# A change to a kernel

A Trainium2 kernel in raw Bass. Each change is traced through the code before it is run; then its result is given, and at the end why.

## The inputs

From the reference program:

~~~python
D_MODEL = 1024
BATCH = 1
SEQ = 256
DEPTH = 2
CHUNK = 64
SB_BLOCK = 128
EPS = 1e-6
GLA_HEADS = 4
GLA_HEAD_K = 64
GLA_HEAD_V = 128
GLA_DK = GLA_HEADS * GLA_HEAD_K
GLA_DV = GLA_HEADS * GLA_HEAD_V
GLA_GATE_RANK = 16
GLA_GATE_NORMALIZER = 16.0
SB_HEADS = 8
SB_HEAD_DIM = 64
SB_D = SB_HEADS * SB_HEAD_DIM
MIX_WIDTH = GLA_DV + SB_D
IN_WIDTH = 2 * GLA_DK + 2 * GLA_DV + GLA_GATE_RANK + 3 * SB_D
CONV_WIDTH = 31
D_FF = -(-8 * D_MODEL // (3 * 256)) * 256
N_EVEN = (DEPTH + 1) // 2
N_ODD = DEPTH // 2
DEPTH_2 = 1
GRID_W = 64
CTX_LEN = 256
MLA_HEADS = 4
MLA_Q_LORA = 256
MLA_KV_LORA = 128
MLA_NOPE = 128
MLA_ROPE = 64
MLA_V = 128
MLA_WIDTH = MLA_HEADS * MLA_V
ROPE_BASE = 10000.0
ATTN_BLOCK = 128
HG_HEADS = 4
HG_K = 128
HG_V = 64
HG_WIDTH = HG_HEADS * HG_V
HG_CHUNK = 64
FN_GROUPS = 4
FN_GROUP_DIM = 64
FN_WIDTH = FN_GROUPS * FN_GROUP_DIM
MIX_WIDTH_2 = MLA_WIDTH + HG_WIDTH + FN_WIDTH
FFN_HIDDEN = -(-8 * D_MODEL // (3 * 256)) * 256
O_CQ = 0
def setup_inputs(seed=0):
    out = dict(first_inputs(seed))
    for name, value in second_inputs(seed + 1).items():
        if name != "x":
            out[name + "_2"] = value
    return out
def setup_inputs(seed=0):
    import zlib
    import numpy as np
    out = dict(_drawn_inputs(seed))
    spreads = {}
    factors = {'hy_sb_q_norm': 4.834,
     'hy_sb_k_norm': 5.265,
     'cv_b_pw1': 5.537,
     'cv_b_dw': 2.832,
     'cv_ln_b': 5.964,
     'cv_b_pw2': 3.645,
     'ctx_2': 3.852,
     'b_mod_2': 2.721,
     'norm1_g_2': 8.0,
     'norm2_g_2': 16.706,
     'q_norm_g_2': 8.0,
     'kv_norm_g_2': 8.0,
     'hg_norm_g_2': 8.0}
    for name, (base, spread) in spreads.items():
        noise = np.random.default_rng([zlib.crc32(name.encode()), seed]).standard_normal(out[name].shape)
        drawn = base * np.exp(spread * noise) if base else spread * noise
        out[name] = __import__('jax').numpy.asarray(drawn.astype(out[name].dtype))
    for name, factor in factors.items():
        out[name] = (out[name] * factor).astype(out[name].dtype)
    return out
~~~

## The kernel

This version passes the check below. Parts that the changes do not touch are left out, as marked.

~~~python
from contextlib import ExitStack
import numpy as np
P = 128
D, T, KT = 1024, 256, 8
FT = 22
BLK = 16
UNIT = BLK * P
SLOTS, RAW_SLOTS = 3, 2
CHUNK = 64
TAPS = 31
EPS = 1e-6
N_IN1, N_OUT, N_PW1, N_IN2 = 12, 4, 8, 11
N_FFN = 33
MODB = 48
LEVELS = (32, 16, 8, 4, 2, 1)
U_IN1 = 0
U_OUT1 = U_IN1 + N_IN1
U_FFN = [U_OUT1 + N_OUT, 0, 0]
U_PW1 = U_FFN[0] + N_FFN
U_PW2 = U_PW1 + N_PW1
# ... lines 21 to 46 left out
def program(nc, A):
# ... lines 48 to 51 left out
    with ExitStack() as ctx:
        sems = {}
        def S(name):
            if name not in sems:
                sems[name] = ctx.enter_context(nc.semaphore(name))
            return sems[name]
        base = -(-nc.sbuf_base // 64) * 64
        def at(name, kib, cols, dt=F32, parts=P):
            return nc.alloc_sbuf_tensor_at(name, [parts, cols], dt, offset=base + int(kib * 1024))
# ... lines 61 to 63 left out
        X = at("X", 64, KT * T)[:, :].rearrange("p (k t) -> p k t", k=KT)
        a_hi = at("a_hi", 72, KT * 2 * T, F32R)[:, :].rearrange("p (k s t) -> p k s t", k=KT, s=2)
        a_lo = at("a_lo", 88, KT * 2 * T, F32R)[:, :].rearrange("p (k s t) -> p k s t", k=KT, s=2)
        SQ = at("SQ", 104, KT * T)[:, :].rearrange("p (k t) -> p k t", k=KT)
# ... lines 68 to 73 stand in the diff
        par = at("par", 133, N_PAR)[:, :]
# ... lines 75 to 80 stand in the diff
        MOD = at("MOD", 206.5625, 96)[:, :].rearrange("p (n c) -> p n c", c=2)
        GSC = at("GSC", 206.9375, 24)[:, :].rearrange("p (n k) -> p n k", k=8)
        def prm(name, i=0, n=1):
            return par[:, PAR[name][0] + i:PAR[name][0] + i + n]
# ... lines 85 to 87 left out
        PS = ctx.enter_context(nc.psum_tensor("PS", [P, 8, 512], F32))[:, :, :]
# ... lines 89 to 111 left out
        SBM = at("SBM", 125, 2 * 768)[:, :].rearrange("p (g e n) -> p g e n", g=2, e=2)
        PE_TILES = (5, 6, 7)
        RING = 24
# ... lines 115 to 120 stand in the diff
        ZF = at("ZF", 156, 4096)[:, :].rearrange("p (d s h t) -> p d s h t", d=2, s=2, h=4)
        XO = at("XO", 172, 10 * T)[:, :].rearrange("p (n t) -> p n t", n=10)
        CKV = at("CKV", 182, 1024)[:, :].rearrange("p (n t) -> p n t", n=2)
# ... lines 124 to 137 left out
        MXS = at("MXS", 130, 32)[:, :]
# ... lines 139 to 168 left out
        def split_hi(act, u, slot, rslot, n):
            act.wait_ge(S(f"raw_loaded{rslot}"), n * 16)
            if not (isinstance(u, int) and u < SLOTS):
                act.wait_ge(S("unit_done"), u - (SLOTS - 1))
            nc.scalar.activation(w_hi[:, slot, :], raw[:, rslot, :], ACT.Copy).then_inc(S("hi_done"), 1)
        def split_lo(dve, u, slot, rslot):
            dve.wait_ge(S("hi_done"), u + 1)
            dve.tensor_tensor(w_lo[:, slot, :], raw[:, rslot, :], w_hi[:, slot, :].bitcast(F32),
                              ALU.subtract).then_inc(S("lo_done"), 1)
# ... lines 178 to 189 left out
        def feature_unit(slot, outs, src, wait_k=None):
            for nb in range(2):
                for k in range(KT):
                    if nb == 0 and wait_k is not None:
                        wait_k(k)
                    H, L = wblk(slot, nb * KT + k)
                    last = split_mm(outs[nb], H, L, a_hi[:, k, src, :], a_lo[:, k, src, :], k == 0, k == KT - 1)
            return last
# ... lines 198 to 206 left out
        NORMS = ["mix0", "ffn0", "mix1", "ffn1", "ctx", "mix2", "ffn2", "final"]
        def norm_src(n):
            return CTX if NORMS[n] == "ctx" else X
        def wait_x(eng, n, j):
            if n == 0:
                eng.wait_ge(S("x_loaded"), 16)
            elif NORMS[n] == "ctx":
# ... lines 214 to 223 stand in the diff
                table(before)
            for j in range(4):
# ... lines 226 to 242 stand in the diff
                else:
# ... lines 244 to 249 stand in the diff
                if k == 0 and n > 0:
                    pe.wait_ge(S("norm_rs"), n)
                i = nc.tensor.matmul(PS[:, 6, 0:T], ones, SQ[:, k, :], start=k == 0, stop=k == KT - 1)
            i.then_inc(S("norm_ss"), 1)
        def norm_dve(dve, n, gain, shift=None, split=True):
            x = norm_src(n)
            dve.wait_ge(S("norm_rs"), n + 1)
            if NORMS[n] == "mix2":
                dve.wait_ge(S("act_lo"), ACT_LO["mix2"])
            for k in range(KT):
                dve.scalar_tensor_tensor(HN[:, k, :], x[:, k, :], gain(k), RS, ALU.mult, ALU.mult)\
                    .then_inc(S("norm_hn"), 1)
            if not split:
                return
            s = 1 if NORMS[n] == "ctx" else 0
            for j in range(4):
                dve.wait_ge(S("norm_hi"), 4 * (n) + j + 1)
                ks = slice(2 * j, 2 * j + 2)
                if shift is None:
                    dve.tensor_tensor(a_lo[:, ks, s, :], HN[:, ks, :], a_hi[:, ks, s, :].bitcast(F32), ALU.subtract)\
                        .then_inc(S("act_lo"), 1)
                else:
                    for k in (2 * j, 2 * j + 1):
                        i = dve.scalar_tensor_tensor(a_lo[:, k, s, :], HN[:, k, :], shift(k),
                                                     a_hi[:, k, s, :].bitcast(F32), ALU.add, ALU.subtract)
                    i.then_inc(S("act_lo"), 1)
        ACT_LO = {"mix0": 0, "o1": 4, "ffn0": 8, "mix1": 12, "cv": 16, "ffn1": 20, "ctx": 24, "mix2": 28, "o2": 32,
                  "ffn2": 36}
        def wait_act(pe, event, k):
            pe.wait_ge(S("act_lo"), ACT_LO[event] + k // 2 + 1)
# ... lines 280 to 284 left out
        def mix_split_dve(dve, m):
            for j in range(4):
                ks = slice(2 * j, 2 * j + 2)
                dve.wait_ge(S("mix_hi"), 4 * m + j + 1)
                dve.tensor_tensor(a_lo[:, ks, 0, :], MIX[:, ks, :], a_hi[:, ks, 0, :].bitcast(F32), ALU.subtract)\
                    .then_inc(S("act_lo"), 1)
        def out_units_pe(pe, u0, event, update):
            for j in range(N_OUT):
                u = u0 + j
                pe.wait_ge(S("lo_done"), u + 1)
                if j >= 2:
                    pe.wait_ge(S("x_updated"), 4 * update + j - 1)
                outs = [PS[:, 4 + j % 2, nb * T:(nb + 1) * T] for nb in range(2)]
# ... lines 298 to 304 stand in the diff
            for b in range(4):
                nc.tensor.matmul(PS[:, b, :], zero[:, 0:P], zero, start=True, stop=True)
# ... lines 307 to 315 stand in the diff
                for kk in range(2):
                    pe.wait_ge(S("h_lo_done"), (j + f * PAIRS) * 2 + kk + 1)
                    for nb in range(KT):
                        H, L = wblk(slot, kk * KT + nb)
# ... lines 320 to 326 stand in the diff
                    for q in range(3):
                        u = i * 6 + (u0 + 2 + 3 * r + q)
# ... lines 329 to 342 stand in the diff
                hi(act, u0 + q + 2)
                evac(u0 + q, q, 0, 0)
            def turn(i):
                for r in range(2):
                    for q in range(3):
                        v = u0 + 2 + 3 * r + q
                        w = v + 2
                        if not (isinstance(i, int) and i * 6 + w >= UNITS):
                            split_hi(act, i * 6 + w, w % SLOTS, w % RAW_SLOTS, i * 3 + (w // RAW_SLOTS + 1))
                        if q < 2:
                            evac(i * 6 + v, q, (1 + r) % 2, i * 2 + (1 + r))
            turns = (PAIRS - 1) // 2
            with act.Fori(0, turns - 1) as i:
# ... lines 356 to 368 stand in the diff
            for q in range(2):
                lo(dve, u0 + q + 2)
                evac(u0 + q, q, 0, 0)
            def turn(i):
                for r in range(2):
                    for q in range(3):
                        v = u0 + 2 + 3 * r + q
                        w = v + 2
                        if not (isinstance(i, int) and i * 6 + w >= UNITS):
                            split_lo(dve, i * 6 + w, w % SLOTS, w % RAW_SLOTS)
                        if q < 2:
                            evac(i * 6 + v, q, (1 + r) % 2, i * 2 + (1 + r))
            turns = (PAIRS - 1) // 2
            with dve.Fori(0, turns - 1) as i:
                turn(i)
            turn(turns - 1)
            lo(dve, u0 + N_FFN + 1)
            dve.wait_ge(S("unit_done"), u0 + N_FFN)
            for j in range(4):
                if gate is None:
# ... lines 389 to 405 stand in the diff
        @block.sync
        def _(sp):
            sp.dma_start(X.rearrange("p k t -> p (k t)"), A["xT"]).then_inc(S("x_loaded"), 16)
            for u in range(RAW_SLOTS):
                sp.dma_start(raw[:, u, :], raw_ap(u)).then_inc(S(f"raw_loaded{u}"), 16)
            with sp.Fori(0, UNITS // RAW_SLOTS - 1) as i:
                for s in range(RAW_SLOTS):
# ... lines 413 to 432 stand in the diff
            pe.wait_ge(S("par_loaded"), 16)
            for k in range(KT):
                pe.wait_ge(S("norm_hn"), k + 1)
                i = nc.tensor.matmul(PS[0:16, 3, 0:T], par[:, PAR["wglr"][0] + 16 * k:PAR["wglr"][0] + 16 * k + 16],
                                     HN[:, k, :], start=k == 0, stop=k == KT - 1)
            i.then_inc(S("glr_mm"), 1)
            def in1(u):
                pe.wait_ge(S("lo_done"), u + 1)
                if u == 0:
                    pe.wait_ge(S("act_lo"), 4)
                if u >= 2:
                    pe.wait_ge(S(f"proj{u % 2}_copied"), u // 2)
                outs = [PS[:, 4 + u % 2, t * T:(t + 1) * T] for t in range(2)]
# ... lines 446 to 449 left out
                last.then_inc(S("unit_done"), 1)
            def qk_ss(j):
                pe.wait_ge(S("qk_sq"), j + 1)
                if j == 0:
                    pe.wait_ge(S("norm_rs"), 1)
# ... lines 455 to 544 left out
                i.then_inc(S("sb_o"), 1)
            sb_z(0)
            sb_z(1)
# ... lines 548 to 573 stand in the diff
                    n = i_ * TAPS + j
                    pe.wait_ge(S("diag_built"), n + 1)
                    nc.tensor.matmul(PS[:, i_, 0:T], DG[:, n % RING, :], CU[:, k, j:j + T], start=j == 0,
                                     stop=j == TAPS - 1).then_inc(S("diag_used"), 1)
            for k in range(KT):
                if k in PE_TILES:
                    pe.wait_ge(S("cv_pe_done"), PE_TILES.index(k) + 1)
                elif k in (0, 2):
# ... lines 582 to 596 stand in the diff
            for j in range(5):
                u = U_IN2 + j
                pe.wait_ge(S("lo_done"), u + 1)
                if j >= 2:
                    pe.wait_ge(S("in2_read"), j - 1)
                if j == 0:
                    pe.wait_ge(S("act_lo"), ACT_LO["mix2"] + 4)
                b = 2 * (j % 2)
                feature_unit(u % SLOTS, [PS[:, b + nb, :].rearrange("p (s t) -> p s t", s=2) for nb in range(2)],
                             slice(0, 2)).then_inc(S("unit_done"), 1)
            pe.wait_ge(S("lo_done"), U_IN2 + 6)
            pe.wait_ge(S("in2_read"), 4)
            token_unit((U_IN2 + 5) % SLOTS, [(s, t, PS[:, 2 + s, t * T:(t + 1) * T]) for s in range(2)
                                             for t in range(2)]).then_inc(S("unit_done"), 1)
            for j in range(5):
# ... lines 612 to 615 left out
                feature_unit(u % SLOTS, [PS[:, 4 + j % 2, nb * T:(nb + 1) * T] for nb in range(2)], 0)\
                    .then_inc(S("unit_done"), 1)
# ... lines 618 to 773 left out
        def _(act):
# ... lines 775 to 804 left out
            for a in range(2):
                i = nc.scalar.activation(GE[:, a * T:(a + 1) * T], PS[:, 3, a * T:(a + 1) * T], ACT.Abs,
                                         bias=prm("bgate", a))
# ... lines 808 to 814 left out
            nc.scalar.activation(DEC, CUM.rearrange("p (m c) -> p m c", c=CHUNK)[:, :, CHUNK - 1], ACT.Exp,
                                 scale=1.0 / 16).then_inc(S("gla_exp"), 1)
# ... lines 817 to 830 left out
            nc.scalar.activation(OG, banks(2, 4), ACT.Copy, scale=CHUNK ** -0.5).then_inc(S("og_done"), 1)
            act.wait_ge(S("og_done"), 1)
            nc.scalar.activation(OR, OG, ACT.Square).then_inc(S("og_sq"), 1)
# ... lines 834 to 838 left out
            nc.scalar.activation(OR, banks(0, 2), ACT.Ln, scale=1.0 / P, bias=prm_eps).then_inc(S("og_rs"), 1)
            act.wait_ge(S("og_rs"), 1)
            nc.scalar.activation(OR, OR, ACT.Exp, scale=-0.5).then_inc(S("og_rs"), 1)
# ... lines 842 to 845 left out
            def sb_log(g):
# ... lines 847 to 853 left out
                nc.scalar.activation(l, l, ACT.Exp, scale=-1.0).then_inc(S("sb_a"), 1)
                act.wait_ge(S("sb_a"), 3 * g + 2)
                nc.scalar.activation(l, l, ACT.Ln, bias=1.0).then_inc(S("sb_a"), 1)
            def sb_weights(g):
                act.wait_ge(S("sb_lz2"), g + 1)
                nc.scalar.activation(SBZ[:, g % 3], SBZ[:, g % 3], ACT.Exp).then_inc(S("sb_exp"), 1)
            def sb_store(g):
                act.wait_ge(S("sb_o"), g + 1)
                nc.scalar.activation(MIX[:, 4 + g, :], PS[:, 6, 0:T], ACT.Copy).then_inc(S("sb_o_read"), 1)
# ... lines 863 to 878 left out
                    act.wait_ge(S("sb_o_read"), 2 * (j - 1))
            mix_split_act(act, 0, mix1_ready)
# ... lines 881 to 889 stand in the diff
                    act.wait_ge(S("diag_used"), n - RING + 1)
                nc.scalar.activation(DG[:, n % RING, :], ident, ACT.Copy, scale=prm("wdw", k * TAPS + j))\
# ... lines 892 to 901 stand in the diff
            i_ = 0
            for n in range(RING, RING + len(PE_TILES) * TAPS):
                if n < len(PE_TILES) * TAPS:
                    diagonal(n)
                if n - RING + 1 == TAPS * (i_ + 1):
                    act.wait_ge(S("diag_used"), TAPS * (i_ + 1))
                    k = PE_TILES[i_]
                    nc.scalar.activation(HN[:, k, :], PS[:, i_, 0:T], ACT.Identity, bias=prm("bdw", k))\
# ... lines 910 to 913 left out
            nc.scalar.activation(MU, PS[:, 6, 0:T], ACT.Copy, scale=1.0 / D).then_inc(S("ln_mu"), 1)
# ... lines 915 to 919 left out
            nc.scalar.activation(RS, PS[:, 6, T:2 * T], ACT.Ln, scale=1.0 / D, bias=prm_eps).then_inc(S("ln_a"), 1)
            act.wait_ge(S("ln_a"), 1)
            nc.scalar.activation(RS, RS, ACT.Exp, scale=-0.5).then_inc(S("ln_a"), 1)
            table(SILU)
            for j in range(4):
                for k in (2 * j, 2 * j + 1):
                    act.wait_ge(S("ln_n"), k + 1)
                    i = nc.scalar.activation(SQ[:, k, :], HN[:, k, :], ACT.Silu, bias=prm("lnb", k))
                i.then_inc(S("ln_silu"), 1)
                act.wait_ge(S("ln_silu"), j + 1)
                nc.scalar.activation(a_hi[:, 2 * j:2 * j + 2, 0, :], SQ[:, 2 * j:2 * j + 2, :], ACT.Copy)\
# ... lines 931 to 938 stand in the diff
            norm_act(act, 5, lambda k: MOD[:, k, 0:1])
            for j in range(N_IN2):
                u = U_IN2 + j
                hi(act, u + 2)
                act.wait_ge(S("unit_done"), u + 1)
                if j == 0:
                    nc.scalar.activation(CKV, PS[:, 0:2, :], ACT.Copy).then_inc(S("in2_read"), 1)
# ... lines 946 to 954 left out
                else:
                    b = 4 + (j - 6) % 2
                    nc.scalar.activation(XO[:, 2 * (j - 6):2 * (j - 6) + 2, :].rearrange("p a n -> p (a n)"),
                                         PS[:, b, :], ACT.Copy).then_inc(S("in2_read"), 1)
            act.wait_ge(S("fn_mm"), 1)
            nc.scalar.activation(FC, banks(0, 2), ACT.Copy).then_inc(S("fc_done"), 1)
# ... lines 961 to 965 left out
            nc.scalar.activation(SQ2[:, 512:1024], CKV[:, 0, :], ACT.Square).then_inc(S("ml_sq"), 1)
# ... lines 967 to 975 left out
            nc.scalar.activation(RS2[:, 512:1024], RS2[:, 512:1024], ACT.Exp, scale=-0.5).then_inc(S("ml_rs"), 1)
            act.wait_ge(S("ml_q"), 1)
            nc.scalar.activation(QP, PS[:, 2, :], ACT.Copy).then_inc(S("ml_q_read"), 1)
            nc.scalar.activation(QN.rearrange("p h t -> p (h t)"), banks(0, 2), ACT.Copy).then_inc(S("ml_q_read"), 1)
            for h in range(4):
                act.wait_ge(S("ml_k"), h + 1)
                nc.scalar.activation(KN[:, h, :], PS[:, (4, 5, 0, 1)[h], :], ACT.Copy).then_inc(S("ml_k_read"), 1)
            for t in range(4):
                act.wait_ge(S("ml_v"), t + 1)
                nc.scalar.activation(VT[:, t, :], PS[:, (2, 4, 5, 0)[t], :], ACT.Copy).then_inc(S("ml_v_read"), 1)
            scale = 192 ** -0.5
            def ml_exp(i):
# ... lines 988 to 992 left out
                nc.scalar.activation(PR[:, i % 2, :], PS[:, (1, 3)[i % 2], :], ACT.Exp, scale=scale,
                                     bias=MXS[:, i:i + 1], accum_out=MXS[:, 8 + i:9 + i]).then_inc(S("ml_exp"), 1)
# ... lines 995 to 1058 left out
        def _(dve):
# ... lines 1060 to 1125 left out
            dve.scalar_tensor_tensor(OG, OG, prm("glan"), OR, ALU.mult, ALU.mult).then_inc(S("r_dve"), 1)
# ... lines 1127 to 1139 left out
            def sb_keep(g):
# ... lines 1141 to 1145 left out
                dve.tensor_scalar(SBK, z, 0.125, 0.0, ALU.mult, ALU.max).then_inc(S("sb_v"), 1)
                dve.wait_ge(S("sb_v"), 3 * g + 1)
                dve.scalar_tensor_tensor(SBK, SBK, -1.0, SBL[:, g % 2], ALU.mult, ALU.subtract).then_inc(S("sb_v"), 1)
# ... lines 1149 to 1151 left out
                dve.tensor_tensor(SBM[:, g % 2], SBK, mb, ALU.mult).then_inc(S("sb_keep"), 1)
                if g == 3:
                    dve.wait_ge(S("sb_o"), 1)
                dve.scalar_tensor_tensor(SBZ[:, g % 3], z, 0.125, SBK, ALU.mult, ALU.add).then_inc(S("sb_v"), 1)
            def sb_add(g):
                dve.wait_ge(S("sb_v"), 3 * g + 3)
                dve.wait_ge(S("sb_between"), g + 1)
                dve.tensor_tensor(SBZ[:, g % 3], SBZ[:, g % 3], PS[:, 4:6, 0:384], ALU.add).then_inc(S("sb_lz2"), 1)
            def sb_mask(g):
# ... lines 1161 to 1163 left out
                dve.tensor_tensor(w, w, m, ALU.mult).then_inc(S("sb_w"), 1)
            for g in range(6):
# ... lines 1166 to 1168 left out
                    lo(dve, 14)
                if g >= 2:
                    sb_mask(g - 2)
# ... lines 1172 to 1178 stand in the diff
                            dve.wait_ge(S("lo_done"), u0 + 2)
# ... lines 1180 to 1199 stand in the diff
                    gate(gated_)
                    gated_ += 1
                dve.wait_ge(S("cu_done"), group[-1] + 1)
                for j in range(TAPS):
                    for k in group:
                        u, w = CU[:, k, j:j + T], prm("wdw", k * TAPS + j)
                        if j == 0:
                            dve.tensor_scalar(HN[:, k, :], u, w, prm("bdw", k), ALU.mult, ALU.add)\
# ... lines 1208 to 1216 left out
            dve.wait_ge(S("tap_done"), (KT - len(PE_TILES)) * TAPS)
# ... lines 1218 to 1226 left out
            for j in range(4):
                ks = slice(2 * j, 2 * j + 2)
                dve.wait_ge(S("cv_hi"), j + 1)
                dve.tensor_tensor(a_lo[:, ks, 0, :], SQ[:, ks, :], a_hi[:, ks, 0, :].bitcast(F32), ALU.subtract)\
                    .then_inc(S("act_lo"), 1)
            def biased(j):
                for e in range(2):
                    k = 2 * j + e
# ... lines 1235 to 1242 stand in the diff
                .then_inc(S("modv"), 1)
            dve.wait_ge(S("modv"), 1)
# ... lines 1245 to 1251 stand in the diff
            for j in range(N_IN2):
                lo(dve, U_IN2 + j + 2)
            dve.wait_ge(S("cst2_loaded"), 16)
            dve.wait_ge(S("ml_rs"), 1)
            for k in range(2):
                i = dve.scalar_tensor_tensor(CQN[:, k, :], XO[:, k, :], prm("qng", k), RS2[:, 0:T], ALU.mult, ALU.mult)
            i.then_inc(S("ml_n"), 1)
            dve.scalar_tensor_tensor(CKN, CKV[:, 0, :], prm("kvg"), RS2[:, 512:1024], ALU.mult, ALU.mult)\
# ... lines 1260 to 1265 left out
            dve.tensor_tensor(v2(QR), v2(PS[:, 3, :]), sin2, ALU.mult).then_inc(S("rope"), 1)
            dve.tensor_tensor(v2(QP), v2(QP), cos2, ALU.mult).then_inc(S("rope"), 1)
            dve.tensor_tensor(KPE[:, 0:T], PS[:, 6, 0:T], c2("sin"), ALU.mult).then_inc(S("rope"), 1)
            dve.tensor_tensor(KPE[:, T:2 * T], CKV[:, 1, 0:T], c2("cos"), ALU.mult).then_inc(S("rope"), 1)
            dve.wait_ge(S("rope"), 4)
            dve.tensor_tensor(QR, QR, QP, ALU.add).then_inc(S("rope_done"), 1)
            dve.tensor_tensor(KPE[:, 0:T], KPE[:, 0:T], KPE[:, T:2 * T], ALU.add).then_inc(S("rope"), 1)
            dve.wait_ge(S("rope"), 5)
            dve.tensor_copy(KPE[:, T:2 * T], CKV[:, 1, T:2 * T]).then_inc(S("rope_done"), 1)
            def ml_max(i):
                dve.wait_ge(S("ml_s"), i + 1)
                dve.reduce_max(MXS[:, i:i + 1], PS[:, (1, 3)[i % 2], :], AX.X).then_inc(S("ml_max"), 1)
# ... lines 1278 to 1291 left out
            dve.tensor_scalar(QQ, QQ, 1.0, None, ALU.add).then_inc(S("hg_q"), 1)
# ... lines 1293 to 1295 left out
            dve.tensor_tensor(QQ, QQ, XO[:, 2:6, :].rearrange("p k t -> p (k t)"), ALU.mult).then_inc(S("hg_q"), 1)
# ... lines 1297 to 1413 left out
            dve.tensor_scalar(ZG, ZG, 1.0, None, ALU.add).then_inc(S("hg_f"), 1)
# ... lines 1415 to 1417 left out
            dve.tensor_tensor(ZG, ZG, XO[:, 6:8, :].rearrange("p k t -> p (k t)"), ALU.mult).then_inc(S("hg_f"), 1)
            dve.wait_ge(S("hg_r"), 3)
            for a in range(2):
                dve.scalar_tensor_tensor(OH[:, a * T:(a + 1) * T], OH[:, a * T:(a + 1) * T], prm("hgg", a),
                                         RSO[:, a * T:(a + 1) * T], ALU.mult, ALU.mult).then_inc(S("hg_f"), 1)
            dve.wait_ge(S("hg_f"), 5)
            dve.tensor_tensor(MIX[:, 4:6, :].rearrange("p k t -> p (k t)"), OH, ZG, ALU.mult).then_inc(S("hg_out"), 1)
            mix_split_dve(dve, 1)
            def gated(j):
                for e in range(2):
                    k = 2 * j + e
                    i = dve.scalar_tensor_tensor(X[:, k, :], PS[:, 4 + j % 2, e * T:(e + 1) * T], MOD[:, 16 + k, 0:1],
                                                 X[:, k, :], ALU.mult, ALU.add)
                i.then_inc(S("x_updated"), 1)
            residual_units(U_OUT2, gated)
            norm_dve(dve, 6, lambda k: GSC[:, 2, k:k + 1], lambda k: MOD[:, 24 + k, 0:1])
            ffn_dve(dve, 2, lambda k: MOD[:, 40 + k, 0:1])
            norm_dve(dve, 7, lambda k: prm("fing", k), split=False)
        @block.gpsimd
# ... lines 1437 to 1458 stand in the diff
    return a.reshape(k // P, P, n // P, P).transpose(2, 0, 1, 3)
def _feature_units(blocks):
    b = np.stack(blocks)
    return b.reshape(-1, BLK, P, P).transpose(0, 2, 1, 3).reshape(-1, P, UNIT)
def _token_units(w):
    return w.reshape(KT, P, -1, 256).transpose(2, 1, 0, 3).reshape(-1, P, UNIT)
# ... lines 1465 to 1475 left out
def _constants():
# ... lines 1477 to 1480 left out
    after = (i[:, None] > i[None, :]).astype(np.float32)
    before = (i[:, None] < i[None, :]).astype(np.float32)
# ... lines 1483 to 1489 left out
    masks.append(np.eye(P, dtype=bool))
# ... lines 1491 to 1556 left out
def kernel(**inputs):
# ... lines 1558 to 1562 left out
    A = {k: nc.dram_tensor(k, a.shape, mybir.dt.float32, kind="ExternalInput").ap() for k, a in arrays.items()}
    A["out"] = nc.dram_tensor("out", (P, KT * T), mybir.dt.float32, kind="ExternalOutput").ap()
# ... lines 1565 to 1568 left out
~~~

## The check

Each version is built for the chip and then run in the instruction-level simulator with its race detector on. The run must end, and the outputs must be finite and agree with the reference within bounds. A version can fail by a data race, a semaphore race, a deadlock, NaN or inf, wrong values, a read of memory that it has not written, or a refusal by the build. The simulator fills memory that was never written with NaN and refuses most reads of bytes that still belong to an earlier tile. The race detector takes semaphore waits and drains, with what follows from them, as order. Queue order serves between TensorE's matmuls and transposes, except in the row-tile case below; on another engine it does not order a compute instruction's write after an earlier compute instruction's read, whatever the distance. It also counts as data races, when nothing orders them, two engines on one PSUM bank and 32-partition quadrant, reads included; two matmuls from different row tiles of one tiling mode into one bank and quadrant; and two Pool instructions in which different Q7 cores both read or both write the same 16 partitions, the cores being counted from each operand's start partition. A wait on an engine's compute instruction covers its earlier compute instructions. Most reads of SBUF or PSUM bytes last written under another tensor's name are refused, padding included.

## Change 1, to the kernel above

~~~diff
--- before.py
+++ after.py
@@ -68,6 +68,7 @@
         HN = at("HN", 112, KT * T)[:, :].rearrange("p (k t) -> p k t", k=KT)
         h_hi = at("h_hi", 120, 4 * T, F32R)[:, :].rearrange("p (j f t) -> p j f t", j=2, f=2)
         h_lo = at("h_lo", 124, 4 * T, F32R)[:, :].rearrange("p (j f t) -> p j f t", j=2, f=2)
+        GU = at("GU", 112, 4 * T)[:, :].rearrange("p (f t) -> p f t", f=2)
         SG = at("SG", 128, 2 * T)[:, :].rearrange("p (f t) -> p f t", f=2)
         HF = at("HF", 130, 2 * T)[:, :].rearrange("p (f t) -> p f t", f=2)
         RS = at("RS", 132, T)[:, :]
@@ -75,6 +76,7 @@
         cst = at("cst", 137, N_CST)[:, :]
         zero = at("zero", 138.5, 512, BF16)[:, :]
         modraw = at("modraw", 140, 2 * 1024)[:, :].rearrange("p (s n) -> p s n", s=2)
+        modraw4 = at("modraw4", 140, 4 * 1024)[:, :].rearrange("p (s n) -> p s n", s=4)
         MIX = at("MIX", 148, KT * T)[:, :].rearrange("p (k t) -> p k t", k=KT)
         cst2 = at("cst2", 190, N_CS2)[:, :]
         CSL = at("CSL", 206.5, 16)[:, :].rearrange("p (k c) -> p k c", c=2)
@@ -115,6 +117,7 @@
         DG = at("DG", 120, RING * P)[:, :].rearrange("p (n m) -> p n m", n=RING)
         PADT = T + 32
         CU = at("CU", 156, KT * PADT)[:, :].rearrange("p (k t) -> p k t", k=KT)
+        PWR = at("PWR", 177, 4 * T)[:, :].rearrange("p (f t) -> p f t", f=2)
         SIG = at("SIG", 166, 2 * T)[:, :].rearrange("p (f t) -> p f t", f=2)
         CTX = at("CTX", 168, KT * T)[:, :].rearrange("p (k t) -> p k t", k=KT)
         MU = at("MU", 176, T)[:, :]
@@ -214,10 +217,20 @@
                 eng.wait_ge(S("ctx_loaded"), 16)
             else:
                 eng.wait_ge(S("x_updated"), 4 * (RES[n]) + j + 1)
+        FOLDED = {1: "ffnn0", 2: "mixn1", 3: "ffnn1"}
+        HALF = {1: 1, 2: 0, 3: 1}
+        NORM_HN = {0: 0, 4: 1, 5: 2, 6: 3, 7: 4}
         RES = {1: 0, 2: 1, 3: 2, 5: 3, 6: 4, 7: 5}
         LN_EXP, SILU, SIGMOID = "natural_log_exp_and_others", "silu_and_others", "sigmoid_and_others"
         def table(name):
             nc.scalar.preload_act_table_set(name)
+        def norm_factor(act, n, after):
+            act.wait_ge(S("norm_ss"), n + 1)
+            nc.scalar.activation(RS, PS[:, 6, 0:T], ACT.Ln, scale=1.0 / D, bias=prm_eps).then_inc(S("norm_ln"), 1)
+            act.wait_ge(S("norm_ln"), n + 1)
+            nc.scalar.activation(RS, RS, ACT.Exp, scale=-0.5).then_inc(S("norm_rs"), 1)
+            if after:
+                table(after)
         def norm_act(act, n, shift=None, split=True, before=None, after=None):
             x = norm_src(n)
             if before:
@@ -226,17 +239,12 @@
                 wait_x(act, n, j)
                 nc.scalar.activation(SQ[:, 2 * j:2 * j + 2, :], x[:, 2 * j:2 * j + 2, :], ACT.Square)\
                     .then_inc(S("norm_sq"), 1)
-            act.wait_ge(S("norm_ss"), n + 1)
-            nc.scalar.activation(RS, PS[:, 6, 0:T], ACT.Ln, scale=1.0 / D, bias=prm_eps).then_inc(S("norm_ln"), 1)
-            act.wait_ge(S("norm_ln"), n + 1)
-            nc.scalar.activation(RS, RS, ACT.Exp, scale=-0.5).then_inc(S("norm_rs"), 1)
-            if after:
-                table(after)
+            norm_factor(act, n, after)
             if not split:
                 return
             s = 1 if NORMS[n] == "ctx" else 0
             for j in range(4):
-                act.wait_ge(S("norm_hn"), 8 * n + 2 * j + 2)
+                act.wait_ge(S("norm_hn"), 8 * NORM_HN[n] + 2 * j + 2)
                 if shift is None:
                     nc.scalar.activation(a_hi[:, 2 * j:2 * j + 2, s, :], HN[:, 2 * j:2 * j + 2, :], ACT.Copy)\
                         .then_inc(S("norm_hi"), 1)
@@ -244,6 +252,25 @@
                     for k in (2 * j, 2 * j + 1):
                         i = nc.scalar.activation(a_hi[:, k, s, :], HN[:, k, :], ACT.Identity, bias=shift(k))
                     i.then_inc(S("norm_hi"), 1)
+        def folded_act(act, n, before=None, after=None):
+            g = prm(FOLDED[n], 0, KT)
+            if before:
+                table(before)
+            for j in range(4):
+                wait_x(act, n, j)
+                for k in (2 * j, 2 * j + 1):
+                    i = nc.scalar.activation(a_hi[:, k, HALF[n], :], X[:, k, :], ACT.Copy, scale=g[:, k:k + 1])
+                i.then_inc(S("norm_hi"), 1)
+                nc.scalar.activation(SQ[:, 2 * j:2 * j + 2, :], X[:, 2 * j:2 * j + 2, :], ACT.Square)\
+                    .then_inc(S("norm_sq"), 1)
+            norm_factor(act, n, after)
+        def folded_lo(dve, n, j):
+            g, s = prm(FOLDED[n], 0, KT), HALF[n]
+            dve.wait_ge(S("norm_hi"), 4 * n + j + 1)
+            for k in (2 * j, 2 * j + 1):
+                i = dve.scalar_tensor_tensor(a_lo[:, k, s, :], X[:, k, :], g[:, k:k + 1], a_hi[:, k, s, :].bitcast(F32),
+                                             ALU.mult, ALU.subtract)
+            i.then_inc(S("act_lo"), 1)
         def norm_pe(pe, n):
             for k in range(KT):
                 pe.wait_ge(S("norm_sq"), 4 * n + k // 2 + 1)
@@ -298,7 +325,7 @@
                 feature_unit(u % SLOTS, outs, 0, (lambda k: wait_act(pe, event, k)) if j == 0 else None)\
                     .then_inc(S("unit_done"), 1)
         PAIRS = FT // 2
-        def ffn_pe(pe, f, event):
+        def ffn_pe(pe, f, event, norm=None, between=None):
             u0 = U_FFN[f]
             if f:
                 pe.wait_ge(S("x_updated"), 4 * (2 * f - 1) + 4)
@@ -307,9 +334,10 @@
             def gate_up(u, slot, fb, j, first=False):
                 pe.wait_ge(S("lo_done"), u + 1)
                 if j is not None:
-                    pe.wait_ge(S("hf_done"), (j - 1 + f * PAIRS) * 2 + fb + 1)
+                    pe.wait_ge(S("gu_done" if norm else "hf_done"), (j - 1 + f * PAIRS) * 2 + fb + 1)
                 outs = [PS[:, 4 + fb, g * T:(g + 1) * T] for g in range(2)]
-                feature_unit(slot, outs, 0, (lambda k: wait_act(pe, event, k)) if first else None)\
+                feature_unit(slot, outs, HALF[norm] if norm else 0,
+                             (lambda k: wait_act(pe, event, k)) if first else None)\
                     .then_inc(S("unit_done"), 1)
             def down(u, slot, j, par_):
                 pe.wait_ge(S("lo_done"), u + 1)
@@ -320,7 +348,12 @@
                         i = split_mm(PS[:, nb // 2, (nb % 2) * T:(nb % 2 + 1) * T], H, L, h_hi[:, par_, kk, :],
                                      h_lo[:, par_, kk, :], False, False, skip_group_check=True)
                 i.then_inc(S("unit_done"), 1)
+            if norm:
+                pe.wait_ge(S("x_updated"), 4 * RES[norm] + 3)
             gate_up(u0, u0 % SLOTS, 0, None, True)
+            if norm:
+                pe.wait_ge(S("x_updated"), 4 * RES[norm] + 4)
+                norm_pe(pe, norm)
             gate_up(u0 + 1, (u0 + 1) % SLOTS, 1, None)
             with pe.Fori(0, (PAIRS - 1) // 2) as i:
                 for r in range(2):
@@ -329,14 +362,20 @@
                         slot = (u0 + 2 + 3 * r + q) % SLOTS
                         if q < 2:
                             gate_up(u, slot, q, i * 2 + (1 + r))
+                            if between:
+                                between(i, 2 * r + q)
                         else:
                             down(u, slot, i * 2 + r, r)
             down(u0 + N_FFN - 1, (u0 + N_FFN - 1) % SLOTS, PAIRS - 1, (PAIRS - 1) % 2)
-        def ffn_act(act, f):
+        def ffn_act(act, f, folded=False):
             u0 = U_FFN[f]
             def evac(u, fb, par_, j):
-                act.wait_ge(S("unit_done"), u + 1)
-                nc.scalar.activation(SG[:, fb, :], PS[:, 4 + fb, 0:T], ACT.Silu).then_inc(S("silu_done"), 1)
+                if folded:
+                    act.wait_ge(S("gu_done"), (j + f * PAIRS) * 2 + fb + 1)
+                    nc.scalar.activation(SG[:, fb, :], GU[:, fb, 0:T], ACT.Silu).then_inc(S("silu_done"), 1)
+                else:
+                    act.wait_ge(S("unit_done"), u + 1)
+                    nc.scalar.activation(SG[:, fb, :], PS[:, 4 + fb, 0:T], ACT.Silu).then_inc(S("silu_done"), 1)
                 act.wait_ge(S("hf_done"), (j + f * PAIRS) * 2 + fb + 1)
                 nc.scalar.activation(h_hi[:, par_, fb, :], HF[:, fb, :], ACT.Copy).then_inc(S("h_hi_done"), 1)
             for q in range(2):
@@ -356,13 +395,21 @@
                 turn(i)
             turn(turns - 1)
             hi(act, u0 + N_FFN + 1)
-        def ffn_dve(dve, f, gate=None):
+        def ffn_dve(dve, f, gate=None, folded=False, behind=None):
             u0 = U_FFN[f]
             def evac(u, fb, par_, j):
                 n = (j + f * PAIRS) * 2 + fb + 1
+                up = PS[:, 4 + fb, T:2 * T]
+                if folded:
+                    dve.wait_ge(S("unit_done"), u + 1)
+                    if isinstance(j, int) and j == 0 and fb == 0:
+                        dve.wait_ge(S("norm_rs"), 2 * f + 2)
+                    dve.tensor_tensor(GU[:, fb, :].rearrange("p (a t) -> p a t", a=2),
+                                      PS[:, 4 + fb, :].rearrange("p (a t) -> p a t", a=2),
+                                      RS.unsqueeze(1).to_broadcast([P, 2, T]), ALU.mult).then_inc(S("gu_done"), 1)
+                    up = GU[:, fb, T:2 * T]
                 dve.wait_ge(S("silu_done"), n)
-                dve.tensor_tensor(HF[:, fb, :], SG[:, fb, :], PS[:, 4 + fb, T:2 * T], ALU.mult)\
-                    .then_inc(S("hf_done"), 1)
+                dve.tensor_tensor(HF[:, fb, :], SG[:, fb, :], up, ALU.mult).then_inc(S("hf_done"), 1)
                 dve.wait_ge(S("h_hi_done"), n)
                 dve.tensor_tensor(h_lo[:, par_, fb, :], HF[:, fb, :], h_hi[:, par_, fb, :].bitcast(F32),
                                   ALU.subtract).then_inc(S("h_lo_done"), 1)
@@ -389,17 +436,21 @@
                     ks = slice(2 * j, 2 * j + 2)
                     dve.tensor_tensor(X[:, ks, :], X[:, ks, :], PS[:, j, :].rearrange("p (k t) -> p k t", k=2),
                                       ALU.add).then_inc(S("x_updated"), 1)
+                    if behind is not None and j:
+                        folded_lo(dve, behind, j - 1)
                 else:
                     for e in range(2):
                         k = 2 * j + e
                         i = dve.scalar_tensor_tensor(X[:, k, :], PS[:, j, e * T:(e + 1) * T], gate(k), X[:, k, :],
                                                      ALU.mult, ALU.add)
                     i.then_inc(S("x_updated"), 1)
+            if behind is not None:
+                folded_lo(dve, behind, 3)
         epsc = at("epsc", 207.1875, 2)[:, :]
         prm_eps = epsc[:, 0:1]
         QK_BANK = (6, 6, 4, 5)
         TAP_GAP = 12
-        MOD_EARLY = 28
+        MOD0, MOD1, MOD2, MOD3 = 12, 16, 36, 40
         def half(e):
             return slice(64 * e, 64 * e + 64)
         block = ctx.enter_context(nc.Block())
@@ -413,20 +464,31 @@
                     sp.wait_ge(S("lo_done"), i * RAW_SLOTS + (s + 1))
                     sp.dma_start(raw[:, s, :], raw_ap(i * RAW_SLOTS + (RAW_SLOTS + s)))\
                         .then_inc(S(f"raw_loaded{s}"), 16)
-            sp.wait_ge(S("norm_hn"), 64)
+            sp.wait_ge(S("norm_hn"), 8 * len(NORM_HN))
             sp.dma_start(A["out"], HN.rearrange("p k t -> p (k t)")).then_inc(S("out_stored"), 16)
             sp.wait_ge(S("out_stored"), 16)
         @block.tensor
         def _(pe):
+            def mod_block(m, slot, count, src, out):
+                pe.wait_ge(S(f"mod_loaded{slot}"), count * 16)
+                if isinstance(m, int) and m == 0:
+                    pe.wait_ge(S("csl_done"), 1)
+                for k in range(KT):
+                    i = nc.tensor.matmul(out, src[:, slot, k * P:(k + 1) * P], CSL[:, k, :], start=k == 0,
+                                         stop=k == KT - 1)
+                i.then_inc(S("mod_done"), 1)
             def mod_blocks(a, b):
                 for m in range(a, b):
-                    pe.wait_ge(S(f"mod_loaded{m % 2}"), 16 * (m // 2 + 1))
-                    if m == 0:
-                        pe.wait_ge(S("csl_done"), 1)
-                    for k in range(KT):
-                        i = nc.tensor.matmul(PS[:, 7, 2 * m:2 * m + 2], modraw[:, m % 2, k * P:(k + 1) * P],
-                                             CSL[:, k, :], start=k == 0, stop=k == KT - 1)
-                    i.then_inc(S("mod_done"), 1)
+                    out = PS[:, 7, 2 * m:2 * m + 2]
+                    if m < MOD0:
+                        mod_block(m, m % 2, m // 2 + 1, modraw, out)
+                    else:
+                        s = m % 4
+                        mod_block(m, s, (MOD0 // 2 if s < 2 else 0) + (m - MOD0) // 4 + 1, modraw4, out)
+            def mod_ffn(i, s):
+                m = i * 4 + (MOD1 + s)
+                mod_block(m, s, i + ((MOD0 // 2 if s < 2 else 0) + (MOD1 - MOD0) // 4 + 1), modraw4,
+                          PS[:, 7, bass.ds(i * 8 + 2 * (MOD1 + s), 2)])
             pe.wait_ge(S("cst_loaded"), 16)
             pe.wait_ge(S("memset_done"), 3)
             norm_pe(pe, 0)
@@ -548,26 +610,26 @@
             for g in range(6):
                 if g < 4:
                     sb_between(g)
-                mod_blocks(4 * g, 4 * g + 4)
+                mod_blocks(2 * g, 2 * g + 2)
                 if g < 2:
                     sb_z(g + 2)
                 if 1 <= g < 5:
                     sb_out(g - 1)
             pe.wait_ge(S("sb_lz2"), 4)
             out_units_pe(pe, U_OUT1, "o1", 0)
-            norm_pe(pe, 1)
-            mod_blocks(24, 26)
-            ffn_pe(pe, 0, "ffn0")
-            norm_pe(pe, 2)
-            mod_blocks(26, MOD_EARLY)
+            mod_blocks(MOD0, MOD1)
+            ffn_pe(pe, 0, "ffn0", 1, mod_ffn)
+            mod_blocks(MOD2, MOD2 + 4)
             for j in range(N_PW1):
                 u = U_PW1 + j
                 pe.wait_ge(S("lo_done"), u + 1)
                 if j >= 2:
-                    pe.wait_ge(S("cu_done"), j - 1)
+                    pe.wait_ge(S("pw_done"), j - 1)
                 outs = [PS[:, 4 + j % 2, g * T:(g + 1) * T] for g in range(2)]
                 feature_unit(u % SLOTS, outs, 0, (lambda k: wait_act(pe, "mix1", k)) if j == 0 else None)\
                     .then_inc(S("unit_done"), 1)
+                if j == 0:
+                    norm_pe(pe, 2)
             for i_, k in enumerate(PE_TILES):
                 pe.wait_ge(S("cu_done"), k + 1)
                 for j in range(TAPS):
@@ -582,15 +644,14 @@
                     pe.wait_ge(S("tap_done"), (2 if k == 0 else 5) * TAPS)
                 i = nc.tensor.matmul(PS[:, 6, 0:T], ones, HN[:, k, :], start=k == 0, stop=k == KT - 1)
             i.then_inc(S("ln_sum"), 1)
-            mod_blocks(MOD_EARLY, MOD_EARLY + 4)
+            mod_blocks(MOD3, MOD3 + 4)
             for k in range(KT):
                 pe.wait_ge(S("ln_sq"), k // 4 + 1)
                 i = nc.tensor.matmul(PS[:, 6, T:2 * T], ones, SQ[:, k, :], start=k == 0, stop=k == KT - 1)
             i.then_inc(S("ln_ss"), 1)
-            mod_blocks(MOD_EARLY + 4, MODB)
+            mod_blocks(MOD3 + 4, MODB)
             out_units_pe(pe, U_PW2, "cv", 2)
-            norm_pe(pe, 3)
-            ffn_pe(pe, 1, "ffn1")
+            ffn_pe(pe, 1, "ffn1", 3)
             norm_pe(pe, 4)
             norm_pe(pe, 5)
             pe.wait_ge(S("x_updated"), 16)
@@ -881,9 +942,9 @@
             for j in range(1, N_OUT):
                 hi(act, U_OUT1 + j + 2)
             act.dma_start(cst2, A["cst2"]).then_inc(S("cst2_loaded"), 16)
-            norm_act(act, 1, after=SILU)
-            ffn_act(act, 0)
-            norm_act(act, 2, before=LN_EXP, after=SIGMOID)
+            folded_act(act, 1, after=SILU)
+            ffn_act(act, 0, True)
+            folded_act(act, 2, before=LN_EXP, after=SIGMOID)
             def diagonal(n):
                 k, j = PE_TILES[n // TAPS], n % TAPS
                 if n >= RING:
@@ -892,10 +953,10 @@
                     .then_inc(S("diag_built"), 1)
             for j in range(N_PW1):
                 hi(act, U_PW1 + j + 2)
-                act.wait_ge(S("unit_done"), U_PW1 + j + 1)
+                act.wait_ge(S("pw_done"), j + 1)
                 if j >= 2:
                     act.wait_ge(S("cu_done"), j - 1)
-                nc.scalar.activation(SIG[:, j % 2, :], PS[:, 4 + j % 2, T:2 * T], ACT.Sigmoid,
+                nc.scalar.activation(SIG[:, j % 2, :], PWR[:, j % 2, T:2 * T], ACT.Sigmoid,
                                      bias=prm("bpw1", 8 + j)).then_inc(S("sig_done"), 1)
                 for n in range(RING // N_PW1 * j, RING // N_PW1 * (j + 1)):
                     diagonal(n)
@@ -931,8 +992,8 @@
                     .then_inc(S("cv_hi"), 1)
             for j in range(N_OUT):
                 hi(act, U_PW2 + j + 2)
-            norm_act(act, 3, before=LN_EXP, after=SILU)
-            ffn_act(act, 1)
+            folded_act(act, 3, before=LN_EXP, after=SILU)
+            ffn_act(act, 1, True)
             act.wait_ge(S("unit_done"), U_FFN[1] + N_FFN)
             act.dma_start(mlw, A["mlw"]).then_inc(S("mlw_loaded"), 16)
             norm_act(act, 4, lambda k: MOD[:, k, 1:2], before=LN_EXP)
@@ -1172,7 +1233,7 @@
                 if 1 <= g < 5:
                     sb_add(g - 1)
             mix_split_dve(dve, 0)
-            def residual_units(u0, add):
+            def residual_units(u0, add, norm=None):
                 for j in range(N_OUT):
                     if not (u0 == U_OUT1 and j == 0):
                         if u0 == U_PW2 and j == 0:
@@ -1180,20 +1241,34 @@
                         lo(dve, u0 + j + 2)
                     dve.wait_ge(S("unit_done"), u0 + j + 1)
                     add(j)
+                    if norm and j:
+                        folded_lo(dve, norm, j - 1)
+                if norm:
+                    folded_lo(dve, norm, 3)
             def plain(j):
                 ks = slice(2 * j, 2 * j + 2)
                 dve.tensor_tensor(X[:, ks, :], X[:, ks, :], PS[:, 4 + j % 2, :].rearrange("p (k t) -> p k t", k=2),
                                   ALU.add).then_inc(S("x_updated"), 1)
-            residual_units(U_OUT1, plain)
-            norm_dve(dve, 1, lambda k: prm("ffnn0", k))
-            ffn_dve(dve, 0)
-            norm_dve(dve, 2, lambda k: prm("mixn1", k))
+            residual_units(U_OUT1, plain, 1)
+            ffn_dve(dve, 0, folded=True, behind=2)
             dve.memset(CU[:, :, 0:TAPS - 1], 0.0).then_inc(S("cu_zero"), 1)
             dve.wait_ge(S("cu_zero"), 1)
+            def scaled(k):
+                dve.wait_ge(S("unit_done"), U_PW1 + k + 1)
+                if k == 0:
+                    dve.wait_ge(S("norm_rs"), 3)
+                if k >= 2:
+                    dve.wait_ge(S("cu_done"), k - 1)
+                dve.tensor_tensor(PWR[:, k % 2, :].rearrange("p (a t) -> p a t", a=2),
+                                  PS[:, 4 + k % 2, :].rearrange("p (a t) -> p a t", a=2),
+                                  RS.unsqueeze(1).to_broadcast([P, 2, T]), ALU.mult).then_inc(S("pw_done"), 1)
             def gate(k):
+                if k + 1 < KT:
+                    scaled(k + 1)
                 dve.wait_ge(S("sig_done"), k + 1)
-                dve.scalar_tensor_tensor(CU[:, k, TAPS - 1:TAPS - 1 + T], PS[:, 4 + k % 2, 0:T], prm("bpw1", k),
+                dve.scalar_tensor_tensor(CU[:, k, TAPS - 1:TAPS - 1 + T], PWR[:, k % 2, 0:T], prm("bpw1", k),
                                          SIG[:, k % 2, :], ALU.add, ALU.mult).then_inc(S("cu_done"), 1)
+            scaled(0)
             n, gated_ = 0, 0
             for group in ((0, 1), (2, 3, 4)):
                 while gated_ <= group[-1]:
@@ -1235,8 +1310,7 @@
                     i = dve.scalar_tensor_tensor(X[:, k, :], PS[:, 4 + j % 2, e * T:(e + 1) * T], prm("bpw2", k),
                                                  X[:, k, :], ALU.add, ALU.add)
                 i.then_inc(S("x_updated"), 1)
-            residual_units(U_PW2, biased)
-            norm_dve(dve, 3, lambda k: prm("ffnn1", k))
+            residual_units(U_PW2, biased, 3)
             dve.wait_ge(S("mod_done"), MODB)
             dve.tensor_tensor(MOD, PS[:, 7, 0:96].rearrange("p (n c) -> p n c", c=2),
                               prm("bmod", 0, 48).unsqueeze(2).to_broadcast([P, 48, 2]), ALU.add)\
@@ -1245,7 +1319,7 @@
             for n, (sc, c, g) in enumerate(((8, 0, "n1g"), (8, 1, "n1g"), (32, 0, "n2g"))):
                 dve.scalar_tensor_tensor(GSC[:, n, :], MOD[:, sc:sc + 8, c], 1.0, prm(g, 0, 8), ALU.add, ALU.mult)\
                     .then_inc(S("modv"), 1)
-            ffn_dve(dve, 1)
+            ffn_dve(dve, 1, folded=True)
             dve.wait_ge(S("modv"), 4)
             norm_dve(dve, 4, lambda k: GSC[:, 1, k:k + 1], lambda k: MOD[:, k, 1:2])
             norm_dve(dve, 5, lambda k: GSC[:, 0, k:k + 1], lambda k: MOD[:, k, 0:1])
@@ -1437,22 +1511,33 @@
         def _(pool):
             for m in range(2):
                 pool.dma_start(modraw[:, m, :], A["wmod"][m]).then_inc(S(f"mod_loaded{m}"), 16)
-            def load_mod(i):
+            with pool.Fori(0, MOD0 // 2 - 1) as i:
                 for m in range(2):
                     pool.wait_ge(S("mod_done"), i * 2 + (m + 1))
                     pool.dma_start(modraw[:, m, :], A["wmod"][bass.ds(i * 2 + (2 + m), 1)].rearrange("a p n -> (a p) n"))\
                         .then_inc(S(f"mod_loaded{m}"), 16)
-            with pool.Fori(0, MOD_EARLY // 2) as i:
-                load_mod(i)
+            pool.wait_ge(S("mod_done"), MOD0)
+            pool.wait_ge(S("act_lo"), 8)
+            for m in range(4):
+                pool.dma_start(modraw4[:, m, :], A["wmod"][MOD0 + m]).then_inc(S(f"mod_loaded{m}"), 16)
+            def load_mod(i):
+                for m in range(4):
+                    pool.wait_ge(S("mod_done"), i * 4 + (MOD0 + m + 1))
+                    b = i * 4 + (MOD0 + 4 + m)
+                    pool.dma_start(modraw4[:, m, :], A["wmod"][bass.ds(b, 1)].rearrange("a p n -> (a p) n"))\
+                        .then_inc(S(f"mod_loaded{m}"), 16)
             pool.wait_ge(S("x_updated"), 4)
             pool.dma_start(CTX.rearrange("p k t -> p (k t)"), A["ctxT"]).then_inc(S("ctx_loaded"), 16)
+            with pool.Fori(0, (MODB - MOD0) // 4 - 2) as i:
+                load_mod(i)
             for u in range(U_PW1 + 2, U_PW1 + N_PW1 + 2):
                 pool.wait_ge(S("hi_done"), u + 1)
                 pool.wait_ge(S("lo_done"), u)
                 pool.tensor_tensor(w_lo[:, u % SLOTS, :], raw[:, u % RAW_SLOTS, :], w_hi[:, u % SLOTS, :].bitcast(F32),
                                    ALU.subtract).then_inc(S("lo_done"), 1)
-            with pool.Fori(MOD_EARLY // 2, MODB // 2 - 1) as i:
-                load_mod(i)
+            for m in range(MODB - 4, MODB):
+                pool.wait_ge(S("mod_done"), m - 3)
+                pool.dma_start(modraw4[:, m % 4, :], A["wmod"][m]).then_inc(S(f"mod_loaded{m % 4}"), 16)
     print("semaphores", len(sems))
 def _tiles(a):
     k, n = a.shape
~~~

### Trace

1. Hunks in order.
- Tensors: GU at 112 KiB (4 KiB, over HN k 0..3), modraw4 at 140 (16 KiB, over modraw and MIX), PWR at 177 (4 KiB).
- Norm helpers: FOLDED, HALF, NORM_HN; `norm_factor` split out; `norm_hn` count re-indexed; `folded_act` and `folded_lo` write a_hi/a_lo from X·g.
- `ffn_pe`: `gu_done`, half 1, new `x_updated` waits, norm inside, `between` hook. `ffn_act`/`ffn_dve`: GU path, `behind`.
- MOD constants, store wait 40, `mod_block`/`mod_ffn` on bank 7.
- PE order: mod blocks 2 per g, norm 1/3 inside the FFN, norm 2 after PW1 unit 0, `pw_done`.
- ACT: folded norms, SIG from PWR. DVE: `residual_units(norm)`, `scaled`. Pool: new load schedule.

2. Linear algebra. `folded_act` stores f32r(X·g); `folded_lo` stores X·g − a_hi. RS depends only on the token, and tokens are the free dim of `outs`. Multiplying [P,2,T] by RS broadcast over a=2 therefore restores the norm. Gate/up halves are 0:T and T:2T in GU as in PSUM, and bpw1 is added after scaling. The scaled instruction has one PSUM and one SBUF tensor input on DVE, which is legal. The values agree.

3. Do the counters stay aligned? `norm_hi` and `norm_sq` get 4 per norm in order, so `4 * n + j + 1` holds. `norm_rs` gets 1: evac waits 2f+2 = 2 and 4 for n=1 and 3; `scaled` waits 3. `norm_hn` comes only from n=0,4,5,6,7: 5×8 = 40, equal to the sync wait. `act_lo`: o1 ends at 8, ffn0 9..12, mix1 13..16, cv to 20, ffn1 21..24, as in ACT_LO. `gu_done` for f=0,1 is contiguous (22 each), and FFN 2 still uses `hf_done`, which both branches increment.

4. Can the early `folded_lo` deadlock at OUT1? DVE after add(1) waits norm_hi 5. ACT must first pass hi(U_OUT1+5), which needs unit_done U_OUT1+3 and a raw load after lo_done U_OUT1+4. lo(U_OUT1+3) is issued at j=1 before add(1). PE unit j=2 needs x_updated 1 and lo_done U_OUT1+3, both given. So ACT reaches `folded_act`, waits x_updated 1, and posts norm_hi 5. At j=2 and 3 DVE waits 6 and 7 after adding the needed pairs. For PW2 the same sum holds with x_updated 9. For `behind=2`, ACT's last hi is fed by `lo` calls before the unit_done wait, so ACT is free.

5. Is a_hi overwritten while unit OUT1 still reads? The out units read half 0; HALF[1]=1. Mix1 writes half 0 after x_updated 5, long past those reads. ffn1 writes half 1 after FFN 0. The ctx norm writes half 1 on ACT after `unit_done U_FFN[1] + N_FFN`. These are disjoint or ordered.

6. Banks 4 and 5 at FFN start. DVE reads bank 4 for j=0,2 and bank 5 for j=1,3. PE waits `4 * RES[norm] + 3` before bank 4, then +4 before bank 5: 3 and 4 for n=1, 11 and 12 for n=3. Inside the loop only DVE reads the bank, and `gu_done` (j−1) precedes the rewrite. Bank 6: norm 1 follows the sb_o read through the MIX splits; norm 2 is guarded by norm_rs 2; the ln_sum write follows cu_done, hence norm_rs 3. No collision appears.

7. GU lifetime. Next write to GU[fb] follows silu_done (ACT read) and h_hi_done, which follows hf_done (DVE's own read). HF's rewrite is covered too: h_hi_done of the other fb covers the earlier h_lo. Conv taps over GU bytes come later through h_lo_done, down, unit_done. HN is rewritten under its name before later reads, by taps, by ACT tiles 5..7, or by norm 4.

8. Pool loads. Fori excludes its end, since `turn(turns - 1)` follows `Fori(0, turns - 1)`. First loop i=0..4: blocks 2..11; slots 0,1 total 6 loads. After mod_done 12 and act_lo 8 come 12..15. The second loop runs 7 trips: i=0 loads 16..19 behind mod_done 13..16; i=3 loads 28..31 behind 25..28; i=6 loads 40..43 behind 37..40. The tail loads 44..47 behind 41..44. PE count: m=12 slot 0 → 7, slot 2 → 1; mod_ffn i=0 → 8 and 2; i=4 reaches m=35. MOD2 covers 36..39. All agree, with one load in flight per slot.

9. Does the pool order hang? The loop ends on mod_done 40, which PE makes before PW1, so the PW1 `lo_done` work starts in time. The first two PW1 units were split by DVE. Blocks 40..43 are loaded before that work, and 44..47 after it, before PE's last call. The x_updated 4 wait precedes load 16 only, while PE's blocks 12..15 are already loaded. No cycle.

10. modraw4 slots 2,3 lie on MIX (148..156). MIX's last phase-1 reads are ACT's a_hi copy and DVE's split; act_lo 8 covers both. Phase 2 writes to MIX follow `mod_done` MODB on DVE and its dependents. modraw reads end at mod_done 12. Each name is rewritten before it is read.

11. PW1 loop. `scaled(0)` waits unit 0 and norm_rs 3; PE runs norm 2 right after unit 0, so ACT can supply it. gate(0) calls scaled(1), needing unit 1, which is free of `pw_done`. Unit 2 waits pw_done 1. scaled(2) waits cu_done 1, and sig_done 1 was already waited, so PWR[0] is free. Last: gate(7) skips scaled(8). ACT's DG builds now follow pw_done, hence unit_done, hence all downs. PWR 177..181 clears MU (176..177), SIG, CTX, CU; XO follows later. Earlier tenants there are in left-out lines.

12. X and SQ reuse. X's next write follows norm_rs through evac or PW1; `folded_lo` reads are covered by PE's act_lo waits. SQ's rewrites follow norm_ss, and for n=3 follow the cv split via x_updated. RS is rewritten only after norm_ss, behind DVE's GU reads.

13. `PS[:, 7, bass.ds(i * 8 + 2 * (MOD1 + s), 2)]`: last trip 32+38 = 70..71, inside the bank. A register-held matmul destination is the one new build form; the Trainium skill's 4-byte write rule is met by fp32, and it states no ban. Four more semaphore names are added; their total is not printed.

14. Weighing: no fault was found. The riskiest new access is modraw4 over MIX, closed by `pool.wait_ge(S("act_lo"), 8)`; the residual doubt is the dynamic PSUM destination. The forecast is a pass.

Verdict before the run: it passes the check (chance of passing: 84 in 100).

### Result

The version passed the check.

## Why change 1 passed

A near version failed with a data race:

~~~text
RaceCondition: Single-core race (core 0)
WRITE(PWR_96) without proper synchronization with prior op READ(PWR_96) which is DVE instruction #219, but this WRITE is only synchronized with DVE instructions through #217.
[cut]
~~~

From that version to this one:

~~~diff
--- before.py
+++ after.py
@@ -1258,4 +1258,6 @@
                 if k == 0:
                     dve.wait_ge(S("norm_rs"), 3)
+                if k >= 2:
+                    dve.wait_ge(S("cu_done"), k - 1)
                 dve.tensor_tensor(PWR[:, k % 2, :].rearrange("p (a t) -> p a t", a=2),
                                   PS[:, 4 + k % 2, :].rearrange("p (a t) -> p a t", a=2),
~~~

The weakest place is the two-slot buffer PWR, which DVE both reads and rewrites. `gate(k-2)` reads `PWR[:, k % 2, 0:T]`, and `scaled(k)` later overwrites that slot. `gate(k)` calls `scaled(k + 1)` ahead of its own read, so `scaled(2)` is issued straight after `gate(0)`'s product.

In `scaled`, `dve.wait_ge(S("cu_done"), k - 1)` closes this. `gate(k-2)` raises `cu_done` to k-1 on completion, so `scaled(2)` waits for 1 and `scaled(7)` for 6. ACT's reads of the other half are already covered, because `gate(k-2)` waited for `sig_done` k-1.

The near version differs only by lacking this wait, and its message is a WRITE of PWR after an unordered DVE READ, #219, with order only through #217. The pair is likely `scaled(2)` against `gate(0)`. On that reading #217 is `scaled(0)`, which `pw_done` 1 orders before the rewrite through `sig_done` or unit 2, while #219 is `gate(0)`.

The deciding rule is the checker's, as stated with the check: queue order on an engine other than TensorE does not order a compute instruction's write after an earlier compute instruction's read. What the chip does without the wait is not run.

The trace in hindsight. Step 11 decided it: "scaled(2) waits cu_done 1, and sig_done 1 was already waited, so PWR[0] is free" names the line whose absence failed in the near version.

Step 9 is false in "precedes load 16 only": `pool.wait_ge(S("x_updated"), 4)` stands before the CTX load and all of the loads 16..47. The conclusion survives, since blocks 12..15 are issued earlier.

Step 14 ranked modraw4 over MIX above PWR; both are closed by printed waits. The pass settles step 13's doubts about the register-held matmul destination and the semaphore total for build and simulator. Step 12 is false in "RS is rewritten only after norm_ss": the convolution's layer norm also writes RS, from `PS[:, 6, T:2 * T]`, whose matmuls raise `ln_ss`, and the reads of RS to be covered there are those in `scaled`, not the GU ones. The conclusion survives, since PE issues those matmuls after waiting for `cu_done` 8, which covers every `scaled`; ACT's own wait before that write is in left-out lines. Step 11's earlier tenants of PWR's bytes, and `hi` in step 4, rested on left-out lines.

To carry over. When a change adds a two-slot buffer that one DVE queue both reads and rewrites, check that each rewrite comes after a wait that covers the read two uses earlier, directly or through another engine, or after an explicit drain, since the checker takes no write-after-read order from that queue.
